# A change to a kernel

A Trainium2 kernel in raw Bass. Each change is traced through the code before it is run; then its result is given, and at the end why.

## The inputs

From the reference program:

~~~python
D_MODEL = 1024
BATCH = 1
SEQ = 512
DEPTH = 2
HEAD_DIM = 64
D_MIX = D_MODEL
DN_HEADS = 6
DN_WIDTH = DN_HEADS * HEAD_DIM
FX_HEADS = 6
FX_WIDTH = FX_HEADS * HEAD_DIM
POOL_GROUPS = 4
POOL_WIDTH = D_MIX - DN_WIDTH - FX_WIDTH
POOL_GROUP_DIM = POOL_WIDTH // POOL_GROUPS
POOL_WINDOWS = (2, 4, 8, 16)
CONV_WIDTH = 4
DN_CHUNK = 64
FX_BLOCK = 128
D_FF = 2816
N_EXPERTS = 8
TOP_K = 2
D_FF_EXPERT = 1536
N_DENSE = (DEPTH + 1) // 2
N_MOE = DEPTH // 2
EPS = 1e-6
N_IN = 4 * DN_WIDTH + 2 * DN_HEADS + 3 * FX_WIDTH + FX_HEADS + POOL_WIDTH
F32 = jnp.float32
DEPTH_2 = 1
CHUNK = 64
N_MEM = 256
A_HEADS = 8
A_HEAD_DIM = 64
A_WIDTH = A_HEADS * A_HEAD_DIM
DECAY_LORA = 64
AAA_LORA = 64
GATE_LORA = 128
LNX_EPS = 64e-5
B_BLOCKS = 8
B_WIDTH = 512
B_BLOCK_DIM = B_WIDTH // B_BLOCKS
B_CONV = 4
LRU_C = 8.0
X_HEADS = 4
X_HEAD_DIM = D_MODEL // X_HEADS
FFN_CONV = 3
NORM_EPS = 1e-6
RWKV_COLS = 3 * A_WIDTH + DECAY_LORA + AAA_LORA + GATE_LORA
_drawn_inputs = setup_inputs
def setup_inputs(seed=0):
    out = dict(first_inputs(seed))
    for name, value in second_inputs(seed + 1).items():
        if name != "x":
            out[name + "_2"] = value
    return out
def setup_inputs(seed=0):
    import zlib
    import numpy as np
    out = dict(_drawn_inputs(seed))
    spreads = {}
    factors = {'fx_qnorm': 3.849,
     'fx_knorm': 3.444,
     'b_in_2': 2.725,
     'k_k_2': 8.0,
     'k_a_2': 3.254,
     'lnx_g_2': 4.09,
     'lnx_b_2': 8.0,
     'conv_b_b_2': 3.892,
     'b_rg_a_2': 8.0,
     'b_rg_x_2': 8.0,
     'norm_x_g_2': 8.0,
     'norm_mem_g_2': 7.849,
     'ffn_conv_b_2': 33.618,
     'norm_ffn_g_2': 8.0}
    for name, (base, spread) in spreads.items():
        noise = np.random.default_rng([zlib.crc32(name.encode()), seed]).standard_normal(out[name].shape)
        drawn = base * np.exp(spread * noise) if base else spread * noise
        out[name] = __import__('jax').numpy.asarray(drawn.astype(out[name].dtype))
    for name, factor in factors.items():
        out[name] = (out[name] * factor).astype(out[name].dtype)
    return out
~~~

## The kernel

This version passes the check below. Parts that the changes do not touch are left out, as marked.

~~~python
import math
from contextlib import ExitStack
import concourse.bass as bass
from concourse import mybir
F32 = mybir.dt.float32
F32R = mybir.dt.float32r
ALU = mybir.AluOpType
ACT = mybir.ActivationFunctionType
AX = mybir.AxisListType
P = 128
T = 512
D = 1024
DT = D // P
TT = T // P
HD = 64
CH = 64
NCH = T // CH
EPS = 1e-6
BANK = 512
# ... lines 20 to 27 left out
    def name(self, what):
        self.phases += 1
        return f"{what}_{self.phases}"
# ... lines 31 to 37 left out
    def sb(self, name, shape, dt=F32):
        self.tensors += 1
        return self.enter_context(self.nc.sbuf_tensor(f"{self.what}_{self.tensors}_{name}", shape, dt))
    def banks(self, n=8):
        return self.enter_context(self.nc.psum_tensor(f"{self.what}_psum", [P, n, BANK], F32))
    def sem(self, name):
        s = self.m.free_sems.pop() if self.m.free_sems else self.nc.alloc_semaphore(f"{name}_{self.what}_{len(self.sems)}")
        self.sems.append(s)
        return s
# ... lines 47 to 63 left out
    rows, i = [], m.ins
# ... lines 65 to 91 left out
    rows = row_params(m)
# ... lines 93 to 101 left out
    m.eye = persist.sb("eye", [P, CH])
# ... lines 103 to 110 left out
        ps = ph.banks()
# ... lines 112 to 115 left out
        places, at = [], 0
# ... lines 117 to 181 left out
    def __init__(self, m, ph, ps, x, gain, hi, lo, n=T, full=None, rstd=None, keep=None):
# ... lines 183 to 185 left out
        self.rstd = rstd if self.known else keep if keep is not None else ph.sb("rstd", [P, n])
        self.hi_done, self.done = ph.sem("x_rounded"), ph.sem("x_split")
# ... lines 188 to 255 left out
        self.rounded, self.done = ph.sem("y_rounded"), ph.sem("y_done")
# ... lines 257 to 292 left out
        self.rooted, self.scaled, self.rounded, self.done = (ph.sem(f"z_{n}") for n in ("rooted", "scaled", "rounded", "done"))
# ... lines 294 to 324 left out
        kt, width, at = sources[0].shape[1], sum(src.shape[2] for src in sources), 0
# ... lines 326 to 335 left out
        self.after, self.tiles_a_group = after, tiles_a_group
# ... lines 337 to 348 left out
    pairs = groups // 2
# ... lines 350 to 363 left out
def dense_phase(m, make_jobs, what="dense", first=None, then=None, slot_size=SLOT):
    nc = m.nc
    with Phase(m, what) as ph:
        raw = [ph.sb(f"raw{s}", [P, slot_size]) for s in range(2)]
        w_hi = [ph.sb(f"w_hi{s}", [P, slot_size], F32R) for s in range(2)]
        w_lo = [ph.sb(f"w_lo{s}", [P, slot_size], F32R) for s in range(2)]
        ps = ph.banks()
# ... lines 371 to 384 left out
        at = [[0, 0], [0, 0]]
# ... lines 386 to 393 left out
        def place(j, i, k):
            job = jobs[j]
            slot = (group0[j] + k) % 2
            return slot, i * 2 + (group0[j] + k), [
                i * (16 * job.loads[q]) + (land0[j][slot][q] + 16 * job.loads[q] * (k // 2 + 1)) for q in range(2)]
        def bank(j, k):
# ... lines 400 to 414 left out
        def _(sp):
            for j, job in enumerate(jobs):
                def body(i, k, j=j, job=job):
                    slot, unit, _ = place(j, i, k)
# ... lines 419 to 488 left out
        def _(act):
            def round_unit(j, i, k, halves=(0, 1)):
                slot, unit, land = place(j, i, k)
# ... lines 492 to 512 left out
        def _(dve):
            dve.nop().then_inc(split, 4)
            dve.nop().then_inc(taken, 2)
            def rest_unit(j, i, k, halves=(0, 1)):
                slot, unit, _ = place(j, i, k)
# ... lines 518 to 534 left out
        def _(pe):
# ... lines 536 to 581 left out
            for j, job in enumerate(jobs):
                def body(i, k, j=j, job=job):
# ... lines 584 to 587 left out
                    slot, unit, _ = place(j, i, k)
# ... lines 589 to 605 left out
                    for tiles, f in [(tiles, f) for tiles in passes for f in range(job.nf)]:
# ... lines 607 to 631 left out
                        for t in tiles:
# ... lines 633 to 639 left out
                            cols = slice(at * P, (at + 1) * P)
# ... lines 641 to 655 left out
def swiglu_jobs(m, ph, ps, buffers, norm, gate, up, down, ft, first):
# ... lines 657 to 666 left out
    def gate_of(eng, g, b, n):
        eng.tensor_tensor(s[:, :], ps[:, b, :], norm.rstd[:, :], ALU.mult).then_inc(scaled, 1)
    times = ph.sem("times")
    def dve(eng, g, b, n, gate_of=gate_of):
        gate_of(eng, g, b, n)
        eng.tensor_tensor(h[:, :], ps[:, b + 1, :], norm.rstd[:, :], ALU.mult).then_inc(times, 1)
# ... lines 673 to 680 left out
    def dve_down(eng, g, b, n):
        dst = m.xT[:, bass.ds(g * nf, nf), :]
# ... lines 683 to 687 left out
    half = 11
# ... lines 689 to 696 left out
    m.upto = persist.sb("upto", [P, CH])
    m.before = persist.sb("before", [P, CH])
# ... lines 699 to 703 left out
def make_early_masks(m, pool, done):
    pool.memset(m.reset[:, :], 1.0).then_inc(done, 1)
    pool.memset(m.head_rows[:, :], 1.0).then_inc(done, 1)
    pool.wait_ge(done, 2)
    pool.memset(m.reset[:, :].rearrange("p (c t) -> p c t", t=CH)[:, :, 0:1], 0.0).then_inc(done, 1)
    for base, step, mult in ((0, 1, -HD), (HD - 1, -1, HD)):
        pool.affine_select(out=m.head_rows[:, :], in_=m.head_rows[:, :], compare_op=ALU.is_ge, fill=0.0, base=base,
                           pattern=[[step, 3 * P]], channel_multiplier=mult).then_inc(done, 1)
        pool.wait_ge(done, 4 if base == 0 else 5)
def make_masks(m, pool, done):
    n = 0
    def step(ins):
        nonlocal n
        n += 1
        ins.then_inc(done, 1)
        pool.wait_ge(done, n)
    def keep(view, base, pattern, mult, op=ALU.is_ge, fill=0.0):
# ... lines 721 to 723 left out
    for mask, base in ((m.upto, 0), (m.before, -1)):
        step(pool.memset(mask[:, :], 1.0))
        for half in halves:
# ... lines 727 to 729 left out
    for half in halves:
        keep(m.never[half, :], 0, [[0, TT], [1, CH]], -1, fill=-1e30)
        keep(m.eye[half, :], 0, [[-1, CH]], 1, op=ALU.not_equal, fill=1.0)
    for l in range(6):
        b = 1 << l
        blocks = CH // (2 * b)
        mask = m.level[:, l, :]
        step(pool.memset(mask, 1.0))
        for half in halves:
            keep(m.level[half, l, :], 0, [[-2 * b, blocks], [0, 2], [0, b]], 1)
            keep(m.level[half, l, :], b - 1, [[2 * b, blocks], [0, 2], [0, b]], -1)
        step(pool.memset(mask.rearrange("p (j h b) -> p j h b", h=2, b=b)[:, :, 0, :], 0.0))
# ... lines 742 to 745 left out
def chunk_phase(m, r):
    nc = m.nc
    H, pairs = r.heads, r.heads // 2
    L = 6
    with Phase(m, "chunk") as ph:
        nt, nb, x, xt, p1 = (ph.sb(n, [P, pairs, 2, TT, CH]) for n in ("nt", "nb", "x", "xt", "p1"))
        ak, qk = p1, x
# ... lines 753 to 759 stand in the diff
        z_full, z_kept, y_full, y_kept = (ph.sem(s) for s in ("z_full", "z_kept", "y_full", "y_kept"))
        w_full, w_kept, tz_full, tz_kept = (ph.sem(s) for s in ("w_full", "w_kept", "tz_full", "tz_kept"))
        block = ph.enter_context(nc.Block())
        rows = lambda k: slice(k * HD, (k + 1) * HD)
# ... lines 764 to 773 stand in the diff
        by_half = [(k, half, t) for t in range(TT) for k in range(2) for half in range(2)]
        n_forms = 4
        def step_of(l, p):
            return l * pairs + p + 1
        def from_1(l, p):
            return (l - 1) * pairs + p + 1
        @block.gpsimd
        def _(pool):
            for l in range(L):
                for p in range(pairs):
                    if l == 0:
                        pool.wait_ge(formed, n_forms * p + 1)
                    else:
                        pool.wait_ge(p1_full, step_of(l - 1, p))
                    if l == 1:
                        pool.wait_ge(xt_new, p + 1)
                        pool.wait_ge(nt_swapped, p + 1)
# ... lines 791 to 871 stand in the diff
            order = [(l, p) for l in range(1, L) for p in range(pairs)]
            for n, (l, p) in enumerate(order):
                products(l, p)
                if n:
                    squares(*order[n - 1])
            squares(*order[-1])
            for p in range(pairs):
                pe.wait_ge(xt_new, step_of(L - 1, p))
# ... lines 880 to 917 stand in the diff
                dve.wait_ge(masked, p + 1)
# ... lines 919 to 930 stand in the diff
            for l in range(1, L):
                for p in range(pairs):
# ... lines 933 to 946 stand in the diff
    with Phase(m, "scan") as ph:
        ps = ph.banks()
        u_full, u_new, s_full, s_dec, s_new, crossed, begun, full, kept = (
# ... lines 950 to 952 left out
        rows = lambda k: slice(k * HD, (k + 1) * HD)
# ... lines 954 to 960 left out
        def _(pe):
# ... lines 962 to 968 left out
            for c in range(NCH):
# ... lines 970 to 982 left out
                if c < NCH - 1:
                    for k in range(2):
                        for p in range(pairs):
                            cols = slice(p * P + k * HD, p * P + (k + 1) * HD)
# ... lines 987 to 989 left out
                if c < NCH - 1:
                    for k in range(2):
                        for p in range(pairs):
                            cols = slice(p * P + k * HD, p * P + (k + 1) * HD)
# ... lines 994 to 1032 left out
def turn_part(m, ph, ps, pairs, n=T, banks=8):
    nt = n // P
# ... lines 1035 to 1043 left out
    def vector(dve):
        for k, (_, dst, tile) in enumerate(tiles):
            dve.wait_ge(turned, k + 1)
            dve.tensor_copy(dst[:, :, tile * P:(tile + 1) * P],
                            ps[:, k % banks, 0:n].rearrange("p (t n) -> p t n", t=nt)).then_inc(kept, 1)
    return Part(tensor=tensor, vector=vector)
def turn_phase(m, pairs, n=T):
# ... lines 1051 to 1059 left out
def plain_job(m, w, first, groups, nf, dst, hi=None, lo=None, **more):
# ... lines 1061 to 1068 left out
    return Job(groups, nf, load, hi if hi is not None else m.act_hi, lo if lo is not None else m.act_lo, dve, n=more.get("n", T))
def add_job(m, w, ps, nf=2):
    def load(g):
        return two_loads(k_major(w), g * (nf * P), nf)
    def dve(eng, g, b, n):
        dst = m.xT[:, bass.ds(g * nf, nf), :]
# ... lines 1075 to 1079 left out
HALF = DT // 2
COLS = 3 * P
def woven_phase(m, what, make_groups, first, make_aside):
    nc = m.nc
    with Phase(m, what) as ph:
        ph.sb("before_weights", [P, 96])
        raw = [m.early.view(HALF, COLS)] + [ph.sb(f"raw{s}", [P, HALF, COLS]) for s in range(1, 3)]
        w_hi = [ph.sb(f"w_hi{s}", [P, HALF, COLS], F32R) for s in range(2)]
        w_lo = [ph.sb(f"w_lo{s}", [P, HALF, COLS], F32R) for s in range(2)]
        ps = ph.banks()
# ... lines 1090 to 1100 left out
        bank = lambda g: 4 * (g % 2)
# ... lines 1102 to 1245 left out
        ph.sem(n) for n in ("tap", "conv", "silu", "squared", "summed", "logged", "rooted", "normed"))
    (fsquared, fsummed, flogged, frooted, fnormed) = (
        ph.sem(n) for n in ("fsquared", "fsummed", "flogged", "frooted", "fnormed"))
    g_act, g_dve, rows_done, spread, made, turned, kept = (
        ph.sem(n) for n in ("g_act", "g_dve", "rows_done", "spread", "made", "turned", "kept"))
# ... lines 1251 to 1305 left out
    def keep(act, n, dst, p, bank=7):
# ... lines 1307 to 1433 left out
        for rows, total in ((slice(0, HD), into), (slice(HD, P), src)):
# ... lines 1435 to 1507 left out
    def turn(pe, src, p, bank=7):
# ... lines 1509 to 1580 left out
    q, k, v, v_tok, o_t, q_even, k_even = fx.q, fx.k, fx.v, fx.v_tok, fx.o, fx.q_even, fx.k_even
# ... lines 1582 to 1584 left out
        ph.sem(s) for s in ("v_turned", "v_kept", "even_copied", "even_own", "odd_own", "odd_keys"))
    scored, causal, topped, exped, inverse, normed, turned, kept, out_full, out_kept = (
        ph.sem(s) for s in ("scored", "causal", "topped", "exped", "inverse", "normed", "turned", "kept", "out_full", "out_kept"))
# ... lines 1588 to 1720 left out
    pairs, L = 3, 6
    with Phase(m, "core") as ph:
        nt, nb, x, xt, p1 = (ph.sb(n, [P, pairs, 2, TT, CH]) for n in ("nt", "nb", "x", "xt", "p1"))
# ... lines 1724 to 1726 left out
        ps = ph.banks()
        own_0, own_1, own_2, formed, masked = (ph.sem(s) for s in ("own_0", "own_1", "own_2", "formed", "masked"))
        swapped, nt_swapped = ph.sem("swapped"), ph.sem("nt_swapped")
        raw_n, raw_d, raw_q = (ph.sem(s) for s in ("raw_n", "raw_d", "raw_q"))
        low, exped = ph.sem("low"), ph.sem("exped")
        p1_full, p1_kept, x_full, xt_full, x_new, xt_new = (
            ph.sem(s) for s in ("p1_full", "p1_kept", "x_full", "xt_full", "x_new", "xt_new"))
        w_full, w_kept, tz_full, tz_kept = (ph.sem(s) for s in ("w_full", "w_kept", "tz_full", "tz_kept"))
        u_full, u_new, s_full, s_dec, s_new = (ph.sem(s) for s in ("u_full", "u_new", "s_full", "s_dec", "s_new"))
        begun, y_full, y_kept = (ph.sem(s) for s in ("begun", "y_full", "y_kept"))
# ... lines 1737 to 1740 left out
        rows = lambda k: slice(k * HD, (k + 1) * HD)
        chunk = lambda t, half: slice(t * P + half * CH, t * P + (half + 1) * CH)
        cols = lambda p, k: slice(p * P + k * HD, p * P + (k + 1) * HD)
        eight = lambda mask: mask.unsqueeze(1).unsqueeze(1).to_broadcast([P, 2, TT, CH])
        def one(b):
            return ps[:, b, :].rearrange("p (k t n) -> p k t n", k=2, t=TT)
        def at(b, out, k, t):
            return ps[rows(out), b, (k * TT + t) * CH:(k * TT + t + 1) * CH]
        def two(b):
            return ps[:, b:b + 2, 0:TT * CH].rearrange("p k (t n) -> p k t n", t=TT)
        def at_two(b, out, which, t):
            return ps[rows(out), b + which, t * CH:(t + 1) * CH]
        by_chunk = ([(k, half, t) for t in range(TT) for k, half in ((0, 0), (1, 1))] +
                    [(k, half, t) for t in range(TT) for k, half in ((1, 0), (0, 1))])
# ... lines 1755 to 1757 left out
        def step_of(l, p):
            return l * pairs + p + 1
        def from_1(l, p):
            return (l - 1) * pairs + p + 1
# ... lines 1762 to 1782 left out
            def form(b, p, lhs, rhs, done):
                for k, half, t in by_head:
                    last = pe.matmul(at_two(b, half, k, t), lhs[rows(k), p, chunk(t, half)], rhs[rows(k), p, chunk(t, half)],
                                     start=True, stop=True)
                last.then_inc(done, 1)
# ... lines 1788 to 1805 left out
            def swap_halves(p):
                if p >= 2:
                    pe.wait_ge(nt_swapped, p - 1)
                for k, half, t in by_chunk:
                    last = pe.matmul(at(4 + p % 2, 1 - half, k, t), m.eye[rows(half), :], nt[rows(half), p, k, t, :], start=True, stop=True)
                last.then_inc(swapped, 1)
# ... lines 1812 to 2050 left out
def gate_sources(m, l, rows=slice(0, DT)):
# ... lines 2052 to 2068 left out
        fx.v_tok = dn[:, 6:9].rearrange("p a t -> p (a t)").rearrange("p (t n) -> p t n", t=TT)
# ... lines 2070 to 2078 left out
            r.last = s.sb("last", [P, 3, NCH])
# ... lines 2080 to 2099 left out
            r.qb = s.sb("qb", [P, 3, 2, TT, CH])
# ... lines 2101 to 2113 left out
ITEM_COLS = 16
# ... lines 2115 to 2167 left out
def route_phase(m, route, x_tok, x_rows, place, lists, table, slots, spare, piece):
# ... lines 2169 to 2171 left out
    with Phase(m, "route") as ph:
# ... lines 2173 to 2188 left out
        mine, shift, before = (ph.sb(n, [P, N]) for n in ("mine", "shift", "before"))
        RUN, PROB, NTH, ONE = (slice(32 * q, 32 * q + E) for q in range(4))
        DEEP = 3 * 32 + E
        ps = ph.banks()
# ... lines 2193 to 2199 left out
        RING = 5
# ... lines 2201 to 2383 left out
def experts_phase(m, x_rows, y_rows, place, lists, table, slots, spare, piece, then):
    nc = m.nc
    PAIRS = 3
    A, B = 2 * PAIRS, 4
    U = A + B
    RING = 9
# ... lines 2390 to 2392 left out
        for half in group:
# ... lines 2394 to 2398 left out
    SLOT_A, SLOT_B = DT * BANK, 6 * BANK
# ... lines 2400 to 2406 left out
        raw = [ph.sb(f"raw{s}", [P, SLOT_A // 2]) for s in range(RING - 4)]
# ... lines 2408 to 2423 left out
        ps = ph.banks()
# ... lines 2425 to 2754 left out
        place, lists = s.sb("place", [P, TT, ITEM_COLS]), s.sb("lists", [P, TT, ITEM_COLS, 3])
# ... lines 2756 to 2762 left out
class SideTiles:
    def __init__(self, m, gain, rstd, weights, rows, at):
        place = lambda name, shape, offset: m.nc.alloc_sbuf_tensor_at(m.name(name), shape, F32, offset=offset)
        self.m, self.gain, self.rstd, self.weights, self.rows = m, gain, rstd, weights, rows
# ... lines 2767 to 2784 left out
    def tensor(self, pe, ps, n, steps=range(DT)):
# ... lines 2786 to 2803 left out
def rg_part(m, ph, ps, px, py, hi, lo, rg_w, gx, mult, lora_kept):
# ... lines 2805 to 2810 left out
        ph.sem(s) for s in ("gelu", "out", "landed", "conv", "lam_a", "lam_v", "full", "sig", "v_done", "a_done"))
# ... lines 2812 to 2815 left out
    bank = lambda n: n % 6
# ... lines 2817 to 2935 left out
        ps = ph.banks()
# ... lines 2937 to 2997 left out
def lora_part(m, ph, ps, rw, ld, a, g, lora):
    wa, wg = lora.wa, lora.wg
    full, kept, scaled = (ph.sem(s) for s in ("lora_full", "lora_kept", "lora_scaled"))
    def tensor(pe):
        pe.wait_ge(lora.landed, 48)
        for n in range(12):
            q, j = n // 4, n % 4
            cols = slice(j * P, (j + 1) * P)
            if n >= 6:
                pe.wait_ge(kept, n - 5)
            lhs, rhs = ((wa[0:HD, cols], rw[0:HD, 12, :]), (wa[HD:P, cols], rw[HD:P, 12, :]), (wg[:, cols], rw[:, 13, :]))[q]
            pe.matmul(ps[:, n % 6, :], lhs, rhs, start=True, stop=True).then_inc(full, 1)
    def scalar(act):
        for n in range(12):
# ... lines 3012 to 3015 left out
            else:
                dst, name = ((ld, "w0"), (a, "a0"))[q]
# ... lines 3018 to 3023 left out
class KeysPart:
    BANK0 = 2
    def __init__(self, m, ph, ps, rw, a, kk, b, bonus_rows):
        self.m, self.r, self.k, self.a, self.kk, self.b, self.rows = m, rw[:, 0:4], rw[:, 4:8], a, kk, b, bonus_rows
        self.one_less = ph.sb("one_less", [P, 4])
        self.sums = ps[:, self.BANK0:self.BANK0 + 4, :]
        self.done, self.rooted, self.summed = (ph.sem(n) for n in ("keys_done", "keys_rooted", "keys_summed"))
# ... lines 3031 to 3081 left out
    def bonus(self, dve):
# ... lines 3083 to 3085 left out
def rw_scale_part(m, ph, rw, ld, kk, b, bd, kd, last):
# ... lines 3087 to 3089 left out
    scanned, before, a_done, v_done = (ph.sem(s) for s in ("scanned", "before", "a_done", "v_done"))
# ... lines 3091 to 3124 left out
        ps = ph.banks()
# ... lines 3126 to 3162 left out
ASIDE_BANKS = (2, 3, 6, 7)
def rw_out_part(m, ph, ps, y, v, bonus, g, sq, hi, lo, rows, mem_hi, mem_lo, scratch):
# ... lines 3165 to 3169 left out
    mem_landed, mem_squared, mem_logged, mem_rooted, mem_scaled, mem_turned, mem_rounded, mem_done = (
        ph.sem(f"mem_{s}") for s in ("landed", "squared", "logged", "rooted", "scaled", "turned", "rounded", "done"))
    bank = lambda j: ps[:, ASIDE_BANKS[j], :]
# ... lines 3173 to 3176 left out
    def gpsimd(pool):
        pool.memset(lnx_eps[:, :], 64e-5).then_inc(eps_done, 1)
        for j in range(N):
            pool.tensor_tensor(v[:, j, :], v[:, j, :], bonus[:, j, :], ALU.mult).then_inc(weighed, 1)
    def tensor(pe, job, group, f):
        if (job, group, f) == (0, 0, -1):
            for j in range(N):
                pe.matmul(bank(j), m.pair_ones[:, :], y[:, j, :], start=True, stop=True).then_inc(summed, 1)
        if (job, group, f) == (0, 0, 1):
            for j in range(N):
                pe.wait_ge(squared, j + 1)
                pe.matmul(bank(j), m.pair_ones[:, :], sq[:, j, :], start=True, stop=True).then_inc(summed, 1)
# ... lines 3189 to 3196 left out
    def scalar(act, job, group):
# ... lines 3198 to 3201 left out
        if (job, group) == (0, 0):
            act.wait_ge(eps_done, 1)
            for j in range(N):
                act.wait_ge(summed, N + j + 1)
                act.activation(sq[:, j, :], bank(j), ACT.Ln, scale=1.0 / HD, bias=lnx_eps[:, 0:1]).then_inc(logged, 1)
# ... lines 3207 to 3226 left out
        if (job, group) == (3, 2):
            for k in range(DT):
                act.wait_ge(mem_turned, k // 2 + 1)
                act.activation(mem_hi[:, k, :], mem_bank(k), ACT.Copy, scale=col(m, "norm_mem_g", k)).then_inc(mem_rounded, 1)
    def vector(dve, job, group):
# ... lines 3232 to 3253 left out
        if (job, group) == (3, 2):
            for k in range(DT):
                dve.wait_ge(mem_rounded, 2 * (k // 2) + 2)
                dve.scalar_tensor_tensor(out=mem_lo[:, k, :], in0=mem_bank(k), scalar=col(m, "norm_mem_g", k),
                                         in1=mem_hi[:, k, :].bitcast(F32), op0=ALU.mult, op1=ALU.subtract).then_inc(mem_done, 1)
# ... lines 3259 to 3261 left out
def bias_job(m, ph, ps, norm, w, first, groups, nf, dst, name, bias0):
# ... lines 3263 to 3265 left out
    def dve(eng, g, b, n):
        view = ps[:, b:b + nf, :]
        return eng.tensor_tensor(dst[:, bass.ds(g * nf, nf), :], view, norm.times(view, nf), ALU.mult)
    def act(eng, g, b, n):
        eng.wait_ge(job.taken, n + job.base)
        for f in range(nf):
            c = g * nf + (m.columns[name] + bias0 + f)
            x = dst[:, bass.ds(g * nf + f, 1), :]
# ... lines 3274 to 3278 left out
def second_mixer(m):
    i = m.ins
    w = i["w_in_2"][0]
    RW = 14
    m.gate_rows = m.nc.dram_tensor("gate_rows", [P, DT, T], F32).ap()
# ... lines 3284 to 3300 stand in the diff
    gate_rows = m.gate_rows
    if True:
        with Phase(m, "recur") as s:
            side = SideTiles(m, "norm_mix_g", rstd, lambda n: k_major(w)[:, :, (RW + 8 + n) * P:(RW + 9 + n) * P], gate_rows, SIDE_AT)
# ... lines 3305 to 3312 stand in the diff
            row = 4 * T * 4
            ld, a, gx, mult = (fixed(name, [P, 4, T], ld_at + n * row) for n, name in enumerate(("ld", "a", "rg_gx", "rg_mult")))
            assert ld_at + 4 * row <= LORA_AT
            rg_w = [fixed(f"rg_w{q}", [P, 4, HD], LORA_AT + 4 * 4 * P * 2 + q * 4 * HD * 4) for q in range(2)]
            with Phase(m, "pxy") as s2:
                px, py = s2.sb("px", [P, 4, T]), s2.sb("py", [P, 4, T])
                def jobs(ph, ps, norm):
                    rows = bias_job(m, ph, ps, norm, w, 0, 7, 2, rw, "b_in", 0)
                    x, y = (bias_job(m, ph, ps, norm, w, (RW + 4 * q) * P, 2, 2, p, "b_in", RW + 4 * q) for q, p in enumerate((px, py)))
                    x.begin = lora.load
                    return [rows, x, y], shift_beside(m, ph, rw, rows, SIDE_AT)
                dense_phase(m, jobs, "proj2", norm_of(m, "norm_mix_g", full=kkb, keep=rstd), slot_size=2 * DT * P)
                rg_and_keys_phase(m, px, py, m.act_hi[:, 4:8], m.act_lo[:, 4:8], rw, side, lora, ld, a, g, rg_w, gx, mult, kk, b, bonus)
            r.last = s.sb("last", [P, 4, NCH])
            r.a_tok, r.v_tok, r.bd_tok, r.kd_tok = (s.sb(n, [P, TT, 4 * P]) for n in ("a_tok", "v_tok", "bd_tok", "kd_tok"))
            with Phase(m, "ld") as s3:
                assert m.nc.sbuf_base <= ld_at
                s3.sb("room", [P, (ld_at - m.nc.sbuf_base) // 4 + 2 * 4 * T])
                with Phase(m, "bdkd") as s4:
                    kd = s4.sb("kd", [P, 4, T])
                    rw_scale_and_turn_phase(m, rw, ld, kk, b, a, kd, rw[:, 8:12], r, side)
            with Phase(m, "qb") as s5:
# ... lines 3335 to 3351 stand in the diff
            def jobs(ph, ps, norm):
                aside = rw_out_part(m, ph, ps, rw[:, 4:8], rw[:, 8:12], bonus, g, rw[:, 0:4], m.act_hi[:, 0:4], m.act_lo[:, 0:4],
                                    mem_rows, mem_hi, mem_lo, scratch)
                sig, merged, m_hi, times = ph.sem("sig"), ph.sem("merged"), ph.sem("m_hi"), ph.sem("times")
                ga_landed, sig_a = ph.sem("ga_landed"), ph.sem("sig_a")
                def gate_job(dst, tile0):
                    def load(g):
                        return two_loads(k_major(w), g * (2 * P) + tile0 * P, 2)
                    def act(eng, g, b, n):
                        eng.wait_ge(job.taken, n + job.base)
                        for f in range(2):
                            c = g * 2 + (m.columns["b_in"] + tile0 + f)
                            x = dst[:, bass.ds(g * 2 + f, 1), :]
                            eng.activation(x, x, ACT.Sigmoid, bias=m.params[:, bass.ds(c, 1)]).then_inc(sig, 1)
                    def dve(eng, g, b, n):
                        view = ps[:, b:b + 2, :]
                        return eng.tensor_tensor(dst[:, bass.ds(g * 2, 2), :], view, norm.times(view, 2), ALU.mult)
                    job = Job(4, 2, load, h_hi, h_lo, dve, act)
                    return job
                def branch_job(w_branch, first, second):
# ... lines 3372 to 3397 left out
                    def act(eng, g, b, n):
                        eng.wait_ge(merged, n)
                        eng.activation(h_hi[:, bass.ds(g * 2, 2), :], ga[:, bass.ds(g * 2, 2), :], ACT.Copy).then_inc(m_hi, 1)
# ... lines 3401 to 3416 left out
        ps = ph.banks()
# ... lines 3418 to 3510 left out
def rows_job(m, w, first, x_hi, x_lo, dst, ps):
    NF = 2
    def load(g):
        return [k_major(w)[:, half * DT // 2:(half + 1) * DT // 2, bass.ds(g * (NF * P) + first, NF * P)] for half in range(2)]
    def dve(eng, g, b, n):
        return eng.tensor_copy(dst[:, :, bass.ds(g * (NF * P), NF * P)], ps[:, b:b + 2, 0:NF * P])
# ... lines 3517 to 3523 stand in the diff
        v_tok = s.sb("v_tok", [P, 2, D])
        def jobs(ph, ps, norm):
            def dve(eng, g, b, n):
                view = ps[:, b:b + 2, :]
                return eng.scalar_tensor_tensor(out=q[:, bass.ds(g * 2, 2), :], in0=view, scalar=1.0 / 16,
                                                in1=norm.times(view, 2), op0=ALU.mult, op1=ALU.mult)
            q_job = plain_job(m, i["w_cq_2"][0], 0, 4, 2, q, ps=ps)
            q_job.dve = dve
# ... lines 3532 to 3538 stand in the diff
def conv_ffn_phase(m, last):
    i = m.ins
    half = 11
    w = i["w_ffn_in_2"][0]
    def all_jobs(ph, ps, norm):
        buffers, conv, wide, result = swiglu_buffers(ph, half), ph.sb("conv", [P, T]), ph.sb("wide", [P, T]), []
        for s in range(2):
# ... lines 3546 to 3558 left out
            def gate_of(eng, g, b, n, gated=gated, tap=tap, param=param):
                eng.tensor_tensor(wide[:, :], ps[:, b, :], norm.rstd[:, :], ALU.mult).then_inc(gated, 1)
# ... lines 3561 to 3595 left out
def final_phase(m, x, last):
    nc = m.nc
    sq, h = last.sq, last.h
    with Phase(m, "final") as ph:
        root_tok = ph.sb("root_tok", [P, TT])
        rows = ph.sb("rows", [P, TT, D])
        ps = ph.banks()
# ... lines 3603 to 3606 left out
        cols = lambda half: slice(half * BANK, (half + 1) * BANK)
        LATE = range(last.EARLY, DT)
        @block.scalar
        def _(act):
# ... lines 3611 to 3617 left out
            for n in range(0, 2 * TT, 2):
                half, t = pieces[n]
                act.wait_ge(turned, n + 1)
                act.activation(rows[:, t, cols(half)], ps[:, n, :], ACT.Copy, scale=root_tok[:, t:t + 1]).then_inc(copied_even, 1)
        @block.tensor
        def _(pe):
            def turn(n):
                half, t = pieces[n]
                for k in range(4):
                    if t == 0 and 4 * half + k in LATE:
                        pe.wait_ge(weighted, 4 * half + k - last.EARLY + 1)
                    one = pe.transpose(ps[:, n, k * P:(k + 1) * P], h[:, 4 * half + k, t * P:(t + 1) * P], m.ident[:, :])
                one.then_inc(turned, 1)
# ... lines 3631 to 3634 left out
            for t in range(TT):
                one = pe.matmul(ps[:, 7, t:t + 1], sq[:, 0, t * P:(t + 1) * P], m.ones[:, 0:1], start=True, stop=True)
            one.then_inc(summed, 1)
# ... lines 3638 to 3671 left out
        last = LastNorm(m, "norm_final_g")
# ... lines 3673 to 3687 left out
~~~

## The check

Each version is built for the chip and then run in the instruction-level simulator with its race detector on. The run must end, and the outputs must be finite and agree with the reference within bounds. A version can fail by a data race, a semaphore race, a deadlock, NaN or inf, wrong values, a read of memory that it has not written, or a refusal by the build. The simulator fills memory that was never written with NaN and refuses most reads of bytes that still belong to an earlier tile.

## Change 1, to the kernel above

~~~diff
--- before.py
+++ after.py
@@ -753,7 +753,7 @@
         z = r.b_t.rearrange("p j (k t n) -> p j k t n", k=2, t=TT)
         ps = ph.banks()
         formed, masked = ph.sem("formed"), ph.sem("masked")
-        raw_n, raw_q, raw_a, raw_k = (ph.sem(s) for s in ("raw_n", "raw_q", "raw_a", "raw_k"))
+        raw_b, raw_k = ph.sem("raw_b"), ph.sem("raw_k")
         swapped, nt_swapped = ph.sem("swapped"), ph.sem("nt_swapped")
         p1_full, p1_kept, x_full, xt_full, x_new, xt_new = (
             ph.sem(s) for s in ("p1_full", "p1_kept", "x_full", "xt_full", "x_new", "xt_new"))
@@ -764,10 +764,14 @@
         chunk = lambda t, half: slice(t * P + half * CH, t * P + (half + 1) * CH)
         cols = lambda p, k: slice(p * P + k * HD, p * P + (k + 1) * HD)
         eight = lambda mask: mask.unsqueeze(1).unsqueeze(1).to_broadcast([P, 2, TT, CH])
-        def slot(s):
-            return ps[:, 2 * s:2 * s + 2, 0:TT * CH].rearrange("p k (t n) -> p k t n", t=TT)
-        def place(s, out, bank, t):
-            return ps[rows(out), 2 * s + bank, t * CH:(t + 1) * CH]
+        def raw(b, w):
+            return ps[:, b:b + 2, w * TT * CH:(w + 1) * TT * CH].rearrange("p k (t n) -> p k t n", t=TT)
+        def at_two(b, out, bank, t):
+            return ps[rows(out), b + bank, t * CH:(t + 1) * CH]
+        def one(b):
+            return ps[:, b, :].rearrange("p (k t n) -> p k t n", k=2, t=TT)
+        def at(b, out, k, t):
+            return ps[rows(out), b, (k * TT + t) * CH:(k * TT + t + 1) * CH]
         by_chunk = ([(k, half, t) for t in range(TT) for k, half in ((0, 0), (1, 1))] +
                     [(k, half, t) for t in range(TT) for k, half in ((0, 1), (1, 0))])
         by_head = [(k, half, t) for t in range(TT) for half in range(2) for k in range(2)]
@@ -791,81 +795,74 @@
                     pool.tensor_tensor(nb[:, p], nt[:, p], eight(m.level[:, l, :]), ALU.mult).then_inc(masked, 1)
         @block.tensor
         def _(pe):
-            def form(s, p, lhs, rhs, done):
+            def form(b, p, lhs, done):
                 for k, half, t in by_head:
-                    last = pe.matmul(place(s, half, k, t), lhs[rows(k), p, chunk(t, half)], rhs[rows(k), p, chunk(t, half)],
-                                     start=True, stop=True)
+                    both = ps[rows(half), b + k, :].rearrange("p (w t n) -> p w t n", w=2, t=TT)[:, :, t, :]
+                    last = pe.matmul(both, lhs[rows(k), p, chunk(t, half)], r.qa_t(rows(k), p, chunk(t, half)), start=True, stop=True)
                 last.then_inc(done, 1)
             def first_level(p):
                 pe.wait_ge(masked, p + 1)
-                pe.wait_ge(formed, n_forms * min(p + 1, pairs - 1) + 1)
-                if p == pairs - 1 and p:
+                if p:
                     pe.wait_ge(x_new, p)
                 for k, half, t in by_chunk:
-                    last = pe.matmul(place(0, 1 - half, k, t), nb[rows(half), p, k, t, :], m.eye[rows(half), :], start=True, stop=True)
+                    last = pe.matmul(at(4, 1 - half, k, t), nb[rows(half), p, k, t, :], m.eye[rows(half), :], start=True, stop=True)
                 last.then_inc(p1_full, 1)
             def from_v(p):
-                pe.wait_ge(formed, 4 * min(p + 1, pairs - 1) + 4)
-                if p == pairs - 1 and p:
+                pe.wait_ge(formed, 4 * p + 4)
+                if p:
+                    pe.wait_ge(nt_swapped, p)
                     pe.wait_ge(y_kept, p)
-                    pe.wait_ge(z_kept, p)
+                for k, half, t in by_chunk:
+                    last = pe.matmul(at(5, half, k, t), ak[rows(half), p, k, t, :], r.v_tok[rows(half), t, cols(p, k)],
+                                     start=True, stop=True)
+                last.then_inc(z_full, 1)
                 for k, half, t in by_half:
-                    last = pe.matmul(place(2, k, half, t), r.v_tok[rows(half), t, cols(p, k)], qk[rows(half), p, k, t, :],
+                    last = pe.matmul(at_two(6, k, half, t), r.v_tok[rows(half), t, cols(p, k)], qk[rows(half), p, k, t, :],
                                      start=True, stop=True)
                 last.then_inc(y_full, 1)
-                for k, half, t in by_chunk:
-                    last = pe.matmul(place(1, half, k, t), ak[rows(half), p, k, t, :], r.v_tok[rows(half), t, cols(p, k)],
+            def swap_halves(p):
+                pe.wait_ge(z_kept, p + 1)
+                for half in range(2):
+                    last = pe.matmul(ps[rows(1 - half), 5, :], m.eye[rows(half), :], nt[rows(half), p].rearrange("p k t n -> p (k t n)"),
                                      start=True, stop=True)
-                last.then_inc(z_full, 1)
-            def swap_halves(p):
-                for k, half, t in by_chunk:
-                    last = pe.matmul(place(3, 1 - half, k, t), m.eye[rows(half), :], nt[rows(half), p, k, t, :], start=True, stop=True)
                 last.then_inc(swapped, 1)
             for p in range(pairs):
                 if p:
                     pe.wait_ge(formed, 4 * p)
-                if p >= 2:
-                    pe.wait_ge(x_new, p - 1)
-                    pe.wait_ge(z_kept, p - 1)
-                    pe.wait_ge(y_kept, p - 1)
-                    pe.wait_ge(nt_swapped, p - 1)
-                form(0, p, r.b_t, r.a_t, raw_n)
-                form(1, p, r.k_t, r.a_t, raw_a)
-                form(2, p, r.b_t, r.q_t, raw_q)
-                form(3, p, r.k_t, r.q_t, raw_k)
+                form(0, p, r.b_t, raw_b)
+                form(2, p, r.k_t, raw_k)
                 if p:
                     first_level(p - 1)
                     from_v(p - 1)
                     swap_halves(p - 1)
             first_level(pairs - 1)
             from_v(pairs - 1)
-            pe.wait_ge(nt_swapped, pairs - 1)
             swap_halves(pairs - 1)
             def products(l, p):
+                n = from_1(l, p) - 1
                 pe.wait_ge(masked, step_of(l, p))
                 pe.wait_ge(x_new, step_of(l - 1, p))
-                if l == 1:
-                    pe.wait_ge(x_new, pairs)
-                    pe.wait_ge(z_kept, pairs)
                 for k, half, t in by_chunk:
-                    last = pe.matmul(place(p % 2, half, k, t), nb[rows(1 - half), p, k, t, :], x[rows(1 - half), p, k, t, :], start=True,
+                    last = pe.matmul(at(n % 4, half, k, t), nb[rows(1 - half), p, k, t, :], x[rows(1 - half), p, k, t, :], start=True,
                                      stop=True)
                 last.then_inc(p1_full, 1)
             def squares(l, p):
-                pe.wait_ge(p1_kept, from_1(l, p))
+                n = from_1(l, p) - 1
+                pe.wait_ge(p1_kept, n + 1)
                 pe.wait_ge(xt_new, step_of(l - 1, p))
-                if from_1(l, p) > 1:
-                    pe.wait_ge(xt_new, step_of(l, p) - 1)
+                if n >= 2:
+                    pe.wait_ge(xt_new, step_of(l, p) - 2)
                     if l < L - 1:
-                        pe.wait_ge(x_new, step_of(l, p) - 1)
-                else:
+                        pe.wait_ge(x_new, step_of(l, p) - 2)
+                elif n == 0:
+                    pe.wait_ge(x_new, pairs)
                     pe.wait_ge(y_kept, pairs)
                     pe.wait_ge(nt_swapped, pairs)
                 for k, half, t in by_chunk:
                     if l < L - 1:
-                        last_x = pe.matmul(place(2, 1 - half, k, t), xt[rows(half), p, k, t, :], p1[rows(half), p, k, t, :], start=True,
+                        last_x = pe.matmul(at(4 + n % 2, 1 - half, k, t), xt[rows(half), p, k, t, :], p1[rows(half), p, k, t, :], start=True,
                                            stop=True)
-                    last = pe.matmul(place(3, half, k, t), p1[rows(half), p, k, t, :], xt[rows(half), p, k, t, :], start=True, stop=True)
+                    last = pe.matmul(at(6 + n % 2, half, k, t), p1[rows(half), p, k, t, :], xt[rows(half), p, k, t, :], start=True, stop=True)
                 if l < L - 1:
                     last_x.then_inc(x_full, 1)
                 last.then_inc(xt_full, 1)
@@ -880,38 +877,36 @@
                 if p >= 2:
                     pe.wait_ge(w_kept, p - 1)
                 for k, half, t in by_half:
-                    last = pe.matmul(place(p % 2, k, half, t), r.a_tok[rows(half), t, cols(p, k)], xt[rows(half), p, k, t, :],
+                    last = pe.matmul(at_two(2 * (p % 2), k, half, t), r.a_tok[rows(half), t, cols(p, k)], xt[rows(half), p, k, t, :],
                                      start=True, stop=True)
                 last.then_inc(w_full, 1)
-                if p == 1:
+                if p == 2:
                     pe.wait_ge(xt_new, L * pairs)
-                if p >= 2:
-                    pe.wait_ge(tz_kept, p - 1)
                 pe.wait_ge(z_kept, p + 1)
                 for k, half, t in by_chunk:
-                    last = pe.matmul(place(2 + p % 2, half, k, t), xt[rows(half), p, k, t, :], z[rows(half), p, k, t, :],
+                    last = pe.matmul(at(4 + p, half, k, t), xt[rows(half), p, k, t, :], z[rows(half), p, k, t, :],
                                      start=True, stop=True)
                 last.then_inc(tz_full, 1)
         @block.scalar
         def _(act):
             by_feature = lambda dst, p: dst[:, p, :].rearrange("p (t h n) -> p h t n", t=TT, h=2)
             for p in range(pairs):
+                act.wait_ge(z_full, p + 1)
+                act.activation(z[:, p], one(5), ACT.Copy).then_inc(z_kept, 1)
                 act.wait_ge(y_full, p + 1)
-                act.activation(by_feature(r.y_t, p), slot(2), ACT.Copy).then_inc(y_kept, 1)
-                act.wait_ge(z_full, p + 1)
-                act.activation(z[:, p], slot(1), ACT.Copy).then_inc(z_kept, 1)
+                act.activation(by_feature(r.y_t, p), raw(6, 0), ACT.Copy).then_inc(y_kept, 1)
                 act.wait_ge(swapped, p + 1)
                 act.wait_ge(masked, p + 1)
-                act.activation(nt[:, p], slot(3), ACT.Copy).then_inc(nt_swapped, 1)
+                act.activation(nt[:, p], one(5), ACT.Copy).then_inc(nt_swapped, 1)
             for l in range(1, L):
                 for p in range(pairs):
                     act.wait_ge(p1_full, step_of(l, p))
                     if l > 1:
                         act.wait_ge(xt_full, from_1(l - 1, p))
-                    act.activation(p1[:, p], slot(p % 2), ACT.Copy).then_inc(p1_kept, 1)
+                    act.activation(p1[:, p], one((from_1(l, p) - 1) % 4), ACT.Copy).then_inc(p1_kept, 1)
             for p in range(pairs):
                 act.wait_ge(w_full, p + 1)
-                act.activation(by_feature(r.w_t, p), slot(p % 2), ACT.Copy).then_inc(w_kept, 1)
+                act.activation(by_feature(r.w_t, p), raw(2 * (p % 2), 0), ACT.Copy).then_inc(w_kept, 1)
         @block.vector
         def _(dve):
             def first_level(p):
@@ -919,12 +914,12 @@
                 dve.tensor_tensor(xt[:, p], eight(m.eye[:, :]), nb[:, p], ALU.add).then_inc(xt_new, 1)
                 dve.wait_ge(p1_full, p + 1)
                 dve.wait_ge(y_full, p + 1)
-                dve.tensor_tensor(x[:, p], eight(m.eye[:, :]), slot(0), ALU.add).then_inc(x_new, 1)
+                dve.tensor_tensor(x[:, p], eight(m.eye[:, :]), one(4), ALU.add).then_inc(x_new, 1)
             for p in range(pairs):
-                for s, done, dst, mask in ((0, raw_n, nt, m.before), (1, raw_a, ak, m.before), (2, raw_q, r.qb, m.upto),
-                                           (3, raw_k, qk, m.upto)):
+                for b, w, done, dst, mask in ((0, 1, raw_b, nt, m.before), (0, 0, raw_b, r.qb, m.upto), (2, 1, raw_k, ak, m.before),
+                                              (2, 0, raw_k, qk, m.upto)):
                     dve.wait_ge(done, p + 1)
-                    dve.tensor_tensor(dst[:, p], slot(s), eight(mask[:, :]), ALU.mult).then_inc(formed, 1)
+                    dve.tensor_tensor(dst[:, p], raw(b, w), eight(mask[:, :]), ALU.mult).then_inc(formed, 1)
                 if p:
                     first_level(p - 1)
             first_level(pairs - 1)
@@ -933,14 +928,14 @@
                     if l < L - 1:
                         dve.wait_ge(x_full, from_1(l, p))
                         dve.wait_ge(x_new, step_of(l - 1, p))
-                        dve.tensor_tensor(x[:, p], x[:, p], slot(2), ALU.add).then_inc(x_new, 1)
+                        dve.tensor_tensor(x[:, p], x[:, p], one(4 + (from_1(l, p) - 1) % 2), ALU.add).then_inc(x_new, 1)
                     dve.wait_ge(xt_full, from_1(l, p))
                     dve.wait_ge(xt_new, step_of(l - 1, p))
-                    dve.tensor_tensor(xt[:, p], xt[:, p], slot(3), ALU.add).then_inc(xt_new, 1)
+                    dve.tensor_tensor(xt[:, p], xt[:, p], one(6 + (from_1(l, p) - 1) % 2), ALU.add).then_inc(xt_new, 1)
             for p in range(pairs):
                 dve.wait_ge(tz_full, p + 1)
                 dve.tensor_copy(r.tz_tok[:, :, p * P:(p + 1) * P].rearrange("p t (k d) -> p k t d", k=2),
-                                slot(2 + p % 2)).then_inc(tz_kept, 1)
+                                one(4 + p)).then_inc(tz_kept, 1)
 def scan_and_read_phase(m, r, then):
     nc = m.nc
     pairs = r.heads // 2
@@ -3284,17 +3279,17 @@
     with Phase(m, "rstd") as top:
         rstd = top.sb("mix_rstd", [P, T])
         with Phase(m, "mix2") as s:
-            rw = s.sb("rw", [P, RW, T])
-            bonus_at = -(-m.nc.sbuf_base // 32) * 32
-            bonus = s.sb("bonus", [P, 4, T])
-            g_at = -(-m.nc.sbuf_base // 32) * 32
-            g = s.sb("g", [P, 4, T])
+            row_at = lambda n: rows_at + n * T * 4
+            rows_at = -(-m.nc.sbuf_base // 32) * 32
+            all_rows = s.sb("rows", [P, RW + 4 + 4 + 8, T])
+            rw, bonus, g, kkb = (all_rows[:, a:b] for a, b in ((0, RW), (RW, RW + 4), (RW + 4, RW + 8), (RW + 8, RW + 16)))
+            bonus_at, g_at, kkb_at = (row_at(RW + n) for n in (0, 4, 8))
             mem_hi, mem_lo = (m.nc.alloc_sbuf_tensor_at(m.name(n), [P, DT, 2 * P], F32R, offset=at)
                               for n, at in (("mem_hi", bonus_at), ("mem_lo", g_at)))
-            recurrent_part(m, rw, bonus, g, rstd)
-            merge_part(m, rw, bonus, g, rstd, mem_hi, mem_lo)
-            cross_mixer(m, rw[:, 0:8], rw[:, 8:12].rearrange("p a (b n) -> p (a b) n", b=2), mem_hi, mem_lo)
-def recurrent_part(m, rw, bonus, g, rstd):
+            recurrent_part(m, all_rows, rw, bonus, g, kkb, rstd)
+            merge_part(m, rw, bonus, g, rstd, mem_hi, mem_lo, kkb_at)
+            cross_mixer(m, rw[:, 0:8], rw[:, 8:12].rearrange("p a (b n) -> p (a b) n", b=2), mem_hi, mem_lo, kkb_at)
+def recurrent_part(m, all_rows, rw, bonus, g, kkb, rstd):
     i = m.ins
     w = i["w_in_2"][0]
     RW = 14
@@ -3305,8 +3300,8 @@
             lora = LoraWeights(m, LORA_AT)
             r = Rule()
             r.heads, r.decayed = 8, False
-            kkb = s.sb("kkb", [P, 8, T])
             kk, b = kkb[:, 0:4], kkb[:, 4:8]
+            to_keys = RW + 8
             start = -(-m.nc.sbuf_base // 32) * 32
             ld_at = start + 32 * NCH + TT * 4 * P * 4 * 4
             fixed = lambda name, shape, at: m.nc.alloc_sbuf_tensor_at(m.name(name), shape, F32, offset=at)
@@ -3335,17 +3330,19 @@
                 r.qb = s5.sb("qb", [P, 4, 2, TT, CH])
                 r.k_t, r.a_t, r.b_t, r.q_t, r.r_t = rw[:, 4:8], kk, b, rw[:, 0:4], rw[:, 0:4]
                 r.w_t, r.y_t, r.tz_tok, r.u_tok = kk, rw[:, 4:8], r.a_tok, r.a_tok
+                r.qa_t = lambda rows, p, cols: all_rows[rows, p:p + to_keys + 1:to_keys, cols]
                 chunk_phase(m, r)
                 r.states = s5.sb("states", [P, NCH, 4, HD])
                 scan_and_read_phase(m, r, first_tile(w, RW + 16))
-def merge_part(m, rw, bonus, g, rstd, mem_hi, mem_lo):
+def merge_part(m, rw, bonus, g, rstd, mem_hi, mem_lo, h_at):
     i = m.ins
     w = i["w_in_2"][0]
     RW = 14
     gate_rows = m.gate_rows
     if True:
         with Phase(m, "merge") as s:
-            h_hi, h_lo = s.sb("h_hi", [P, DT, T], F32R), s.sb("h_lo", [P, DT, T], F32R)
+            h_hi = m.nc.alloc_sbuf_tensor_at(m.name("merge_h_hi"), [P, DT, T], F32R, offset=h_at)
+            h_lo = s.sb("h_lo", [P, DT, T], F32R)
             ga, gb = rw[:, 0:8], s.sb("gb", [P, DT, T])
             mem_rows = rw[:, 8:12].rearrange("p (t a) n -> p t (a n)", a=2)
             scratch = gb[:, 0:2].rearrange("p a n -> p (a n)")
@@ -3517,7 +3514,7 @@
     job = Job(D // (NF * P), NF, load, x_hi, x_lo, dve)
     job.by_rows, job.heads = True, DT // 2
     return job
-def cross_mixer(m, q, k, mem_hi, mem_lo):
+def cross_mixer(m, q, k, mem_hi, mem_lo, o_at):
     i = m.ins
     M = 256
     with Phase(m, "cr") as s:
@@ -3532,7 +3529,7 @@
             return [q_job, plain_job(m, i["w_ckv_2"][0], 0, 4, 2, k, ps=ps, n=M, hi=mem_hi, lo=mem_lo),
                     rows_job(m, i["w_ckv_2"][0], D, mem_hi, mem_lo, v_tok, ps)]
         dense_phase(m, jobs, "cross_proj", norm_of(m, "norm_x_g", full=q), slot_size=2 * DT * P)
-        o = s.sb("o", [P, DT, T])
+        o = m.nc.alloc_sbuf_tensor_at(m.name("cross_o"), [P, DT, T], F32, offset=o_at)
         cross_attention_phase(m, q, k, v_tok, o, first_tile(i["w_co_2"][0]))
         dense_phase(m, lambda ph, ps, norm: [add_job(m, i["w_co_2"][0], ps)], "w_co",
                     lambda ph, ps: Split(ph, [o[:, t, :] for t in range(DT)], m.act_hi, m.act_lo), first_tile(i["w_ffn_in_2"][0]))
~~~

### Trace

1. Hunks in order.
 - Semaphores `raw_n, raw_q, raw_a, raw_k` become `raw_b, raw_k`.
 - `slot`/`place` become `raw`, `at_two`, `one`, `at`.
 - The PE hunk gives forms banks 0-3, first level bank 4, z and the swap bank 5, y banks 6-7, products banks n % 4, squares banks 4 + n % 2 and 6 + n % 2.
 - w takes banks 0-3 and tz bank 4 + p. ACT and DVE views follow.
 - `second_mixer` makes one 30-row tensor holding rw, bonus, g, kkb. `kkb` leaves "recur"; `r.qa_t` is added.
 - `h_hi` and later `o` are placed at `kkb_at`.

2. Does the fused form fetch the right operands? `all_rows[rows, p:p + to_keys + 1:to_keys, cols]` with `to_keys = RW + 8` = 22 gives rows p and p + 22; for p = 3 that is 3 and 25, inside 30. `kkb` is rows 22 to 29, so row 22 + p is kk, which is `r.a_t`; row p is `rw[:, 0:4]`, which is `r.q_t`. Thus w = 0 is q and w = 1 is a.
   DVE reads `(0, 1, raw_b, nt, m.before)` = b·a, `(0, 0, raw_b, r.qb, m.upto)` = b·q, `(2, 1, raw_k, ak, ...)` = k·a, `(2, 0, raw_k, qk, ...)` = k·q. All four match the old pairing.

3. Is that matmul legal? The moving operand is [64, 2, 64], 128 columns, with a later-dim step of 22 * 512 = 11264 elements, below the 32768 that the Trainium skill's SBUF page shows failing, and no crossing of partitions. The output is [64, 2, 64] with step 256 inside one 2 KiB bank. Every write starts and stops its own group, so cleared bits cost nothing.

4. Can two row tiles meet in one bank and quadrant? Forms: row tile k writes bank b + k. First level: rows(half) writes rows(1 - half) of bank 4, a one-to-one map, so the two row tiles share the bank but not a quadrant. z, swap, products and both squares are one-to-one likewise. y and w: row tile `half` writes bank base + half. The Trainium skill's PSUM page quotes a vendor guide that forbids different row tiles in one bank, but its measured collision for that pair is per bank and quadrant; the mapping keeps to that.

5. Forms loop, pairs = 4. At p = 1, PE waits `formed >= 4`, so DVE has read banks 0-3 for p = 0. It then forms p = 1 and runs `first_level(0)`: `masked >= 1`, bank 4 unused. At p = 2, `first_level(1)` waits `x_new >= 1`, which follows DVE's read of `one(4)`. The last, q = 3, waits `x_new >= 3`. Dropping the old `formed` term is covered because bank 4 never holds a raw form.
   `from_v(3)` waits `formed >= 16`, so ak (15) and qk (16) are written. Pool's `n_forms * p + 1` still names nt, which DVE writes first.

6. Is bank 5 safe, shared by z and the swap? For q = 1: `nt_swapped >= 1` means ACT read swap 0; z is written; `swap_halves` waits `z_kept >= 2`; then the swap is written, and ACT copies it after `swapped >= 2`. For q = 0 the bank is fresh. Banks 6-7 wait `y_kept >= q`. ACT now takes z, then y, then the swap, the order in which PE issues them, so PE's wait on z_kept cannot stall: ACT needs only z_full for it.

7. Do buffer aliases still hold? `qk` is x: DVE writes x[:, q] after `y_full >= q + 1`. `ak` is p1: ACT writes p1[:, p] after the level 1 `p1_full`, which PE raises later than the z matmul, and matmuls complete in program order. z overlays b_t[p], written after z_full, later than form(0, p). y_t overlays k_t[p], written after y_full. nt is rewritten after both `swapped` and `masked`.

8. The swap as one matmul per half: stationary `m.eye[rows(half), :]` is [64, 64], moving is nt flattened to 512 columns, output is 512 fp32, exactly one bank. The column order (k t n) equals that of `one(5)`.

9. Levels. n = 4(l - 1) + p, so products use bank p.
   - First trip, n = 0: bank 0 held raw forms, and `formed >= 16` has been waited by `from_v(3)`.
   - Middle trip, n = 6: bank 2 was last written at n = 2; `squares` for n = 2 waited `p1_kept >= 3` and was issued at iteration 3.
   - Last, n = 19: bank 3 from n = 15, whose squares were issued at iteration 16.
   The ring of four holds.

10. Squares. At n = 0, bank 4 waits `x_new >= 4`, bank 6 waits `y_kept >= 4`, and `nt_swapped >= 4` is held. At n = 1, banks 5 and 7 are covered by those same waits on PE. At n = 2, `xt_new >= step - 2` = 7 - 2 = 5 is the update of n = 0, and `x_new >= 5` likewise. At n = 19 the xt_new wait is 22, the update of n = 17 on bank 7. DVE's `one(4 + n % 2)` and `one(6 + n % 2)` name the same banks.
   Can the added slack deadlock? Products at n = 4 need `x_new >= 5`, from squares of n = 0, issued at iteration 1, so no.

11. Tail. w uses banks 0-3; squares for n = 19 waited `p1_kept >= 20`, so all products were copied. At p = 2, `w_kept >= 1` frees banks 0-1; at p = 3, `w_kept >= 2` frees 2-3. tz at p = 0 and 1 uses banks 4 and 5, last read by the x updates n = 14 and 15; products(5, 3) waited `x_new >= 20`. tz at p = 2 and 3 uses banks 6 and 7, last read at n = 18 and 19; `if p == 2` waits `xt_new >= 24`. Each tz bank is written once, so removing the `tz_kept` wait leaves nothing open. The a_tok columns that DVE overwrites were read by w(p), earlier on PE.

12. Layout. 14 + 4 + 4 + 8 = 30 rows of 2048 B; `bonus_at`, `g_at`, `kkb_at` are rows 14, 18, 22, all 32-byte multiples from the aligned `rows_at`. `row_at` reads `rows_at` only when called, after it is set. mem_hi takes 8 * 256 * 4 = 8192 B, exactly four rows. `h_hi` and `o` need 16384 B, exactly eight.

13. Who else holds kkb's bytes? In "merge" the printed calls use rw, bonus, g, gb and the mem buffers, not kk or b. `o` follows in `cross_mixer`, after merge, still inside "mix2". w_t = kk is read only by the scan, within "recur". How phases close stands in left-out lines.

14. Space. "recur" and "merge" totals are the same as before. Only "cross_proj" grows, by 16 KiB: v_tok 8 KiB beside six 8 KiB slots. Merge keeps h_lo and gb, 32 KiB, over the same 30 rows. The full total cannot be formed, but no overflow shows.

15. Weighing: no fault was met. The riskiest new access is the bank 5 overwrite by the swap, closed by `pe.wait_ge(z_kept, p + 1)`, and the return trip by `pe.wait_ge(nt_swapped, p)`. Remaining doubt lies in the strided two-row operand and the left-out helpers. The forecast is a pass.

Verdict before the run: it passes the check (chance of passing: 85 in 100).

### Result

The version passed the check. It also gave the right result on a Trainium2 chip.

## Why change 1 passed

A near version failed with a data race:

~~~text
PsumBankConflict: PSUM bank conflict (core 0): PE WRITE(chunk_53_psum) and the earlier Activation READ(chunk_53_psum) both use PSUM bank 0, partitions 0-31, and nothing orders them: the earlier instruction is Activation instruction #1065 and engine PE is only synchronized with Activation instructions through #1064.
Prior Instruction I-15837 : ACT Activation wait:S[landed2_proj_5_2]>=1 out=[dt.float32@mix2_27_1_rows_set+11264:[[15360, 128], [64, 2], [128, 4], [1, 64]]] in=[dt.float32@chunk_53_psum_set:[[4096, 128], [512, 2], [1, 256]], 0, 1, 0] func=ActivationFunctionType.Copy  update:S[x_rounded_proj_5_3]++1
[cut]
~~~

From that version to this one:

~~~diff
--- before.py
+++ after.py
@@ -767,6 +767,6 @@
         def raw(b, w):
             return ps[:, b:b + 2, w * TT * CH:(w + 1) * TT * CH].rearrange("p k (t n) -> p k t n", t=TT)
-        def at_two(b, w, out, bank, t):
-            return ps[rows(out), b + bank, (w * TT + t) * CH:(w * TT + t + 1) * CH]
+        def at_two(b, out, bank, t):
+            return ps[rows(out), b + bank, t * CH:(t + 1) * CH]
         def one(b):
             return ps[:, b, :].rearrange("p (k t n) -> p k t n", k=2, t=TT)
@@ -818,5 +818,5 @@
                 last.then_inc(z_full, 1)
                 for k, half, t in by_half:
-                    last = pe.matmul(at_two(6, 0, k, half, t), r.v_tok[rows(half), t, cols(p, k)], qk[rows(half), p, k, t, :],
+                    last = pe.matmul(at_two(6, k, half, t), r.v_tok[rows(half), t, cols(p, k)], qk[rows(half), p, k, t, :],
                                      start=True, stop=True)
                 last.then_inc(y_full, 1)
@@ -875,6 +875,8 @@
             for p in range(pairs):
                 pe.wait_ge(xt_new, step_of(L - 1, p))
+                if p >= 2:
+                    pe.wait_ge(w_kept, p - 1)
                 for k, half, t in by_half:
-                    last = pe.matmul(at_two(2 * (p % 2), p // 2, k, half, t), r.a_tok[rows(half), t, cols(p, k)], xt[rows(half), p, k, t, :],
+                    last = pe.matmul(at_two(2 * (p % 2), k, half, t), r.a_tok[rows(half), t, cols(p, k)], xt[rows(half), p, k, t, :],
                                      start=True, stop=True)
                 last.then_inc(w_full, 1)
@@ -905,5 +907,5 @@
             for p in range(pairs):
                 act.wait_ge(w_full, p + 1)
-                act.activation(by_feature(r.w_t, p), raw(2 * (p % 2), p // 2), ACT.Copy).then_inc(w_kept, 1)
+                act.activation(by_feature(r.w_t, p), raw(2 * (p % 2), 0), ACT.Copy).then_inc(w_kept, 1)
         @block.vector
         def _(dve):
~~~

The near run shows one place that breaks: the reuse of the w banks. `at_two(2 * (p % 2), k, half, t)` puts p = 0 and p = 2 in banks 0-1, p = 1 and p = 3 in banks 2-3, while ACT copies them out with `raw(2 * (p % 2), 0)`. This version keeps `if p >= 2: pe.wait_ge(w_kept, p - 1)`, so PE rewrites bank 0 only after ACT's copy for p = 0.

The near version lacked that wait and gave p = 2 the other columns: `p // 2` chose columns 256-511, while p = 0 used 0-255. No byte was shared, yet the message reports a bank conflict. It names the ACT side: the output at `+11264` is row 22 (22 * 512), `r.w_t` for p = 0, and the input is `chunk_53_psum` with 256 columns per bank. The PE instruction's own line is cut from the message, but in the printed code the only PE write to bank 0 of this PSUM tensor after w for p = 0 is w for p = 2. PE was ordered only through ACT #1064, likely the last p1 copy, which `p1_kept` covers, and not #1065.

The deciding rule is on the PSUM page: two engines collide per bank and quadrant, disjoint columns included. The message agrees. The other reuses of banks are held by `formed`, `y_kept`, `nt_swapped`, `z_kept`, `x_new`, `xt_new` and `p1_kept`.

The trace in hindsight. The forecast was right. Step 11 decided it: "at p = 2, `w_kept >= 1` frees banks 0-1; at p = 3, `w_kept >= 2` frees 2-3", exactly the order the near version lacked. Step 15 ranked bank 5 as riskiest; the near run shows the w banks breaking, and what the bank 5 waits prevent is not run. Open doubts were the two-row operand with its 11264-element step, legality of the fused form, and the space total that could not be formed; the simulator pass settles them for the build and simulator, and the chip result for the values on that run. Step 13's claim that w_t is read only by the scan rests on left-out scan lines.

To carry over. When a change packs two results into different columns of one PSUM bank, check that a wait orders each TensorE write after the other engine's read of that bank and quadrant, since disjoint columns do not separate them.
